# A change to a kernel

A Trainium2 kernel in raw Bass. Each change is traced through the code before it is run; then its result is given, and at the end why.

## The inputs

From the reference program:

~~~python
D_MODEL = 1024
BATCH = 1
SEQ = 512
DEPTH = 1
D_MIX = D_MODEL
D_A = D_MIX // 2
D_B = D_MIX - D_A
HEAD_A = 64
G_A = D_A // HEAD_A
HEAD_B = 64
H_B = D_B // HEAD_B
CHUNK = 128
DECAY_RANK = 64
ICLR_RANK = 64
LN_EPS = 1e-5
GN_EPS = 64e-5
ALPHA = (2 * DEPTH) ** 0.25
BETA = (8 * DEPTH) ** -0.25
N_COLS_A = 3 * D_A
N_COLS_B = 4 * D_B + DECAY_RANK + ICLR_RANK
N_COLS = N_COLS_A + N_COLS_B
DEPTH_2 = 2
N_MIXERS = 2
N_MLA = (DEPTH_2 + 1) // 2
N_HGRN = DEPTH_2 // 2
MLA_HEADS = 8
MLA_Q_LORA = 512
MLA_KV_LORA = 256
MLA_NOPE = 128
MLA_ROPE = 64
MLA_V = 128
ROPE_BASE = 10000.0
ATTN_BLOCK = 128
HGRN_HEADS = 8
HGRN_DK = D_MODEL // HGRN_HEADS
HGRN_DV = D_MODEL // HGRN_HEADS
HGRN_CHUNK = 32
D_FF = 4 * D_MODEL
EPS = 1e-6
_drawn_inputs = setup_inputs
def setup_inputs(seed=0):
    out = dict(first_inputs(seed))
    for name, value in second_inputs(seed + 1).items():
        if name != "x":
            out[name + "_2"] = value
    return out
def setup_inputs(seed=0):
    import zlib
    import numpy as np
    out = dict(_drawn_inputs(seed))
    spreads = {}
    factors = {'ln_v_g': 7.281,
     'ln_v_b': 28.845,
     'gn_g': 4.516,
     'gn_b': 3.895,
     'hgrn_lb_logits_2': 8.0,
     'b_spatial': 3.641}
    for name, (base, spread) in spreads.items():
        noise = np.random.default_rng([zlib.crc32(name.encode()), seed]).standard_normal(out[name].shape)
        drawn = base * np.exp(spread * noise) if base else spread * noise
        out[name] = __import__('jax').numpy.asarray(drawn.astype(out[name].dtype))
    for name, factor in factors.items():
        out[name] = (out[name] * factor).astype(out[name].dtype)
    return out
~~~

## The kernel

This version passes the check below. Parts that the changes do not touch are left out, as marked.

~~~python
from contextlib import ExitStack
import numpy as np
import concourse.bass as bass
from concourse import mybir
F32 = mybir.dt.float32
F32R = mybir.dt.float32r
I32 = mybir.dt.int32
ALU = mybir.AluOpType
ACT = mybir.ActivationFunctionType
AX = mybir.AxisListType.X
P = 128
def block_kernel(nc, x, c, w_ada, b_ada, w_in, mu_b, ln_v_g, ln_v_b, w_spatial, b_spatial, w0, w_up, a0, a_up,
# ... lines 13 to 15 left out
    T, D = x.shape[1], x.shape[2]
    KT = D // P
    TT = T // P
    DA = D // 2
    JA = DA // P
# ... lines 21 to 25 left out
    NQ = FF // D
# ... lines 27 to 36 left out
    with ctx:
# ... lines 38 to 43 left out
        def sem(name):
            return ctx.enter_context(nc.semaphore(name))
# ... lines 46 to 48 left out
        XH = at("resid", 24, [P, KT, T])
# ... lines 50 to 54 left out
        TMP = [at(f"tmp{n}", 120 + 2 * n, [P, T]) for n in range(6)]
        R1 = at("rstd_a", 132, [P, T])
        R2 = at("rstd_b", 134, [P, T])
        SQA = at("sum_sq", 136, [P, T])
        ONES = at("ones", 138, [P, P])
        IDENT = at("ident", 138.5, [P, P])
        BONES = at("head_ones", 139, [P, P])
        COL = at("cols", 139.5, [P, 192])
        MOD = at("mod", 140.25, [P, 24])
        SMALL = at("small", 140.375, [P, 96])
        CST = at("consts", 140.75, [P, 8])
        XTOK = at("x_tok", 72, [P, TT, D])
# ... lines 67 to 83 left out
        PR = at("p_shift", 106, [P, 2, T + 2])
# ... lines 85 to 102 left out
        S = at("state", 113.25, [P, JA, CH])
# ... lines 104 to 168 left out
        OTOK = at("out_tok", 88, [P, TT, D])
        PB = [ctx.enter_context(nc.psum_tensor(f"bank{n}", [P, 512], F32)) for n in range(8)]
        rows, col_of = [], {}
        for name, src, n in (("gains", norm_gains.rearrange("l a (k p) -> (l a k) p", p=P), 8 * KT),
                             ("b_ada", b_ada.rearrange("(k p) -> k p", p=P), 3 * KT),
# ... lines 174 to 193 left out
        n_rows = sum(r[2] for r in rows)
        def col(name, j=0, n=1, p0=0, p1=P):
            return COL[p0:p1, col_of[name] + j:col_of[name] + j + n]
        def gain(layer, which, k):
            return col("gains", (layer * 4 + which) * KT + k)
        A0 = 0
        B0 = A0 + 3 * JA
        O0 = B0 + 4 * JA + 1
# ... lines 202 to 205 left out
        G0 = F0 + 2 * KT * NQ
        W0 = G0 + 4 * HEADS
# ... lines 208 to 212 left out
        pos_loaded = sem("pos_loaded")
        ada_loaded = [sem("ada_loaded0"), sem("ada_loaded1")]
        w_loaded = [sem("w_loaded0"), sem("w_loaded1")]
# ... lines 216 to 222 stand in the diff
        gate_ready = sem("gate_ready")
        free = {n: sem("free_" + n) for n in ("a", "b", "o", "mi", "h", "mo", "f0", "g", "go", "f1")}
        v_turned = sem("v_turned")
# ... lines 226 to 229 left out
        p_copied, p_free, p_mixed = sem("p_copied"), sem("p_free"), sem("p_mixed")
# ... lines 231 to 253 left out
        mx_out, resid_ready = sem("mx_out"), sem("resid_ready")
        m_relu, m_hid, m_hidlo = sem("m_relu"), sem("m_hid"), sem("m_hidlo")
        nm_dev, pre_sq = sem("nm_dev"), sem("pre_sq")
        f_up, f_dn = [sem("free_up0"), sem("free_up1")], [sem("free_dn0"), sem("free_dn1")]
        g_vt, g_vc = sem("g_vt"), sem("g_vc")
# ... lines 259 to 264 stand in the diff
            step(0, 0, None, None)
            with engine.Fori(0, HEADS // 2 - 1) as g:
# ... lines 267 to 279 left out
        def rwkv_pipeline(engine, step):
            step(0, 0, None, None, None, None)
            step(1, 1, 0, 0, None, None)
            with engine.Fori(0, (NCH - 2) // 3) as g:
# ... lines 284 to 299 left out
        def _(sp):
            sp.dma_start(CSIL[:, 0:KT], c.rearrange("a (p j) -> (a p) j", j=KT)).then_inc(c_loaded, 16)
            for n in range(6):
                if n >= 2:
                    sp.wait_ge(ada_used, n - 1)
                if n == 4:
                    for j in range(2):
                        sp.dma_start(WR[:, j, :, :], w_in_v[:, :, j * P:(j + 1) * P]).then_inc(w_loaded[j], 16)
                sp.dma_start(ADA[:, n % 2], ada_v[:, :, n * T:(n + 1) * T]).then_inc(ada_loaded[n % 2], 16)
            def load(c0, src, r=0, kt=8, m=P):
                if c0 >= 2:
                    sp.wait_ge(w_lo, c0 - 1 + r)
                sp.dma_start(WR[:, c0 % 2, 0:kt, 0:m], src).then_inc(w_loaded[c0 % 2], 16)
            with sp.Fori(1, (O0 - 1) // 2) as i:
# ... lines 314 to 316 left out
            with sp.Fori(0, KT // 2) as i:
# ... lines 318 to 322 left out
            with sp.Fori(0, HEADS) as h:
# ... lines 324 to 327 left out
            with sp.Fori(0, KT // 2) as i:
                for s in range(2):
                    load(V0 + s, mla_o_v[:, :, bass.ds(i * 2 * P + s * P, P)], i * 2)
            def load_mlp(l, j0):
                with sp.Fori(0, NQ) as q:
                    with sp.Fori(0, KT // 2) as i:
                        for s in range(2):
                            load(j0 + s, w1_v[l][:, :, bass.ds(q * D + i * 2 * P + s * P, P)], q * 2 * KT + i * 2)
                    with sp.Fori(0, KT // 2) as i:
# ... lines 337 to 340 left out
            with sp.Fori(1, HEADS + 1) as h1:
                for j, part in enumerate((1, 0, 2, 3)):
                    load(G0 + j, hg_in_v[:, :, bass.ds(h1 * P + (part * D - P), P)], h1 * 4 - 4)
            with sp.Fori(0, KT // 2) as i:
# ... lines 345 to 353 stand in the diff
            gp.memset(IDENT[:, :], 0.0)
            gp.memset(BONES[:, :], 0.0)
# ... lines 356 to 362 left out
            gp.affine_select(out=IDENT[:, :], in_=IDENT[:, :], compare_op=ALU.not_equal, fill=1.0, base=0,
# ... lines 364 to 371 left out
            gp.nop().then_inc(const_ready, 1)
# ... lines 373 to 398 left out
            with gp.Fori(0, O0 // 2) as i:
# ... lines 400 to 438 left out
            gp.tensor_tensor(MSKSD[:, :], MSKS[:, :], MSKD[:, :], ALU.mult).then_inc(const_pool, 1)
# ... lines 440 to 444 left out
            gp.affine_select(out=CMASK[:, :], in_=CMASK[:, :], compare_op=ALU.is_ge, fill=NEG, base=0,
                             pattern=[[-1, P]], channel_multiplier=1).then_inc(const_pool, 1)
# ... lines 447 to 451 left out
            with gp.Fori(0, HEADS) as h:
# ... lines 453 to 456 left out
            with gp.Fori(0, KT // 2) as i:
                for s in range(2):
                    low(V0 + s, i * 2)
            with gp.Fori(0, NQ * KT) as i:
# ... lines 461 to 476 left out
            gp.nop().then_inc(const_pool, 1)
            for s in range(2):
                low(G0 + s)
            add_tile_squares(gp, 2)
            with gp.Fori(1, HEADS * 2) as i:
                for s in range(2):
                    low(G0 + s, i * 2)
            with gp.Fori(0, KT // 2) as i:
                for s in range(2):
                    low(W0 + s, i * 2)
            with gp.Fori(0, NQ * KT) as i:
# ... lines 488 to 490 left out
        def _(pe):
            def job(c0, r, fr, n, kt=8, m=P, hi=AH, lo=AL, k0=0, token_major=False, ready=None):
# ... lines 493 to 509 left out
                mm.then_inc(job_done, 1)
            def hold(*waits):
                waits = [(signal, pe.to_reg(n)) for signal, n in waits]
                pe.wait_ge(const_ready, 1)
# ... lines 514 to 541 stand in the diff
                for k in range(KT):
                    pe.wait_ge(act_lo, KT * USE[use] + k + 1)
                    for s in (c0 % 2, 1 - c0 % 2):
# ... lines 545 to 547 left out
                        if k == KT - 1:
                            mm.then_inc(job_done, 1)
            two_jobs(A0, free["a"], "in")
            for i in range(2, 2 * JA):
                job(A0 + i, 0, free["a"], i + 1)
                if i in (3, 4):
                    modulation(i + 1)
            with pe.Fori(0, JA // 2) as i:
                for s in range(2):
                    job(A0 + 2 * JA + s, i * 2, free["a"], i * 2 + s + 1 + 2 * JA)
            pe.wait_ge(v_gelu, 1)
            pe.wait_ge(gate_ready, 1)
            for j in range(JA):
                for t in range(TT):
                    mm = pe.transpose(PB[4 + j][:, t * P:(t + 1) * P], VFM[:, j, t * P:(t + 1) * P], IDENT[:, :])
                mm.then_inc(v_turned, 1)
            pe.wait_ge(wsp_masked, 1)
            for g in range(NH):
                mm = pe.transpose(PB[2 + g // 4][:, (g % 4) * P:(g % 4 + 1) * P], WSP[:, g, :], IDENT[:, :])
            mm.then_inc(wsp_t, 1)
            with pe.Fori(0, 2 * JA) as i:
                for s in range(2):
                    job(B0 + s, i * 2, free["b"], i * 2 + s + 1)
            job(O0 - 1, 0, free["b"], 4 * JA + 1)
# ... lines 572 to 721 left out
            def norm_sum():
                norms[0] += 1
                pe.wait_ge(nm_dve, norms[0])
                pe.matmul(PB[2][:, :], ONES[:, :], SQA[:, :], start=True, stop=True).then_inc(nm_pe, 1)
# ... lines 726 to 734 left out
            pe.wait_ge(const_pool, 2)
# ... lines 736 to 790 left out
            def mlp(l, j0, use):
# ... lines 792 to 807 left out
                with pe.Fori(1, NQ) as q:
# ... lines 809 to 816 left out
            def hgrn(n, o):
                if o is not None:
# ... lines 819 to 822 left out
                    for t in range(TT):
                        mm = pe.transpose(PB[3][:, t * P:(t + 1) * P], KDEC[:, t * P:(t + 1) * P], IDENT[:, :])
                    mm.then_inc(g_sc, 1)
                if o is None:
                    two_jobs(G0, free["g"], "hgrn")
                    norm_sum()
                elif n is not None:
                    job(G0, n * 4, free["g"], n * 4 + 1)
# ... lines 831 to 839 left out
                if n is not None and o is not None:
                    job(G0 + 1, n * 4, free["g"], n * 4 + 2)
# ... lines 842 to 852 left out
                if n is not None:
                    job(G0 + 2, n * 4, free["g"], n * 4 + 3)
                if o is not None:
                    pe.wait_ge(g_sq, o + 1)
                    pe.matmul(PB[7][:, :], ONES[:, :], OSQ[:, :], start=True, stop=True).then_inc(g_ss, 1)
                if n is not None:
                    job(G0 + 3, n * 4, free["g"], n * 4 + 4)
                    if o is not None:
                        pe.wait_ge(g_sd, o + 1)
                    pe.wait_ge(free["g"], n * 4 + 5)
                    for t in range(TT):
                        mm = pe.transpose(PB[7][:, t * P:(t + 1) * P], VF[:, t * P:(t + 1) * P], IDENT[:, :])
                    mm.then_inc(g_vt, 1)
            hgrn(0, None)
            with pe.Fori(1, HEADS) as h:
                hgrn(h, h - 1)
            hgrn(None, HEADS - 1)
# ... lines 870 to 882 stand in the diff
            act.dma_start(XTOK[:, :, :], x[0].rearrange("(t p) d -> p t d", p=P)).then_inc(x_loaded, 16)
            act.wait_ge(c_loaded, 16)
            act.activation(CSIL[:, KT:2 * KT], CSIL[:, 0:KT], ACT.Silu).then_inc(c_ready, 1)
            def high(c0, r=0, kt=8, m=P):
                act.wait_ge(w_loaded[c0 % 2], (c0 // 2 + 1) * 16 + r * 8)
                if c0 >= 2:
                    act.wait_ge(job_done, c0 - 1 + r)
# ... lines 890 to 896 stand in the diff
            for k in range(KT):
                act.activation(AH[:, k, :], XH[:, k, :], ACT.Identity, scale=MOD[:, KT + k:KT + k + 1],
                               bias=MOD[:, k:k + 1]).then_inc(act_hi, 1)
            act.sem_inc(free["a"], 2)
            for i in range(3 * JA):
                if i:
                    high(A0 + i + 1)
                act.wait_ge(job_done, A0 + i + 1)
                if i < JA:
                    act.activation(U[:, i, :], PB[(A0 + i) % 2][:, :], ACT.Gelu_apprx_tanh).then_inc(free["a"], 1)
                elif i < 2 * JA:
                    j = i - JA
                    act.activation(VFM[:, j, :], PB[(A0 + i) % 2][:, :], ACT.Gelu_apprx_tanh)\
                        .then_inc(free["a"], 1)
# ... lines 911 to 913 left out
                else:
                    act.activation(SG[:, i - 2 * JA, :], PB[(A0 + i) % 2][:, :], ACT.Silu).then_inc(free["a"], 1)
# ... lines 916 to 932 stand in the diff
            act.activation(PR[:, 0, 1:T + 1], PB[(O0 - 1) % 2][:, :], ACT.Copy).then_inc(p_copied, 1)
            act.wait_ge(p_mixed, 4 * JA + 1)
            act.activation(WAD[0:64, :], WAD[0:64, :], ACT.Tanh).then_inc(lr_tanh, 1)
            for j in range(JA):
                act.wait_ge(lr_done, j + 1)
                act.activation(SIG[:, j, :], PB[(6 + j) % 8][:, :], ACT.Sigmoid, bias=col("w0", j))
            act.drain()
            act.sem_inc(lr_sig, 1)
            for j in range(JA):
                act.wait_ge(lr_done, JA + j + 1)
                act.activation(ICL[:, j, :], PB[2 + j][:, :], ACT.Sigmoid, bias=col("a0", j))
# ... lines 944 to 958 left out
            def values(k):
                for half in range(2):
                    act.activation(VS[:, :, half * CH:(half + 1) * CH],
                                   RKVG[:, 2 * JA:3 * JA, bass.ds(k * CH, CH)], ACT.Copy)
                act.drain()
                act.sem_inc(ch_vs, 1)
            def step(k1, s1, k2, s2, k3, s3):
                if k1 is not None:
# ... lines 967 to 969 left out
                    for a in range(2):
                        rows_ = slice((1 - a) * CH, (2 - a) * CH)
                        act.activation(UV[s1][rows_, a::2, :],
                                       PB[6][rows_, :].rearrange("p (h d) -> p h d", d=HB)[:, a::2, :], ACT.Copy)
                    act.activation(BKT[s1][:, :, :].rearrange(flat), PB[5][:, :], ACT.Copy)
# ... lines 975 to 977 left out
                    act.activation(X1T[:, :, :].rearrange(flat), PB[2][:, 0:JA * CH], ACT.Copy).then_inc(pw_act, 1)
                    values(following(k1))
                if k2 is not None:
                    act.wait_ge(in_pe, k2 * 4 + 2)
                    act.activation(FMT[:, :, :].rearrange(flat), PB[5][:, 0:JA * CH], ACT.Copy)
                    act.activation(TDT[:, :, :].rearrange(flat), PB[6][:, 0:JA * CH], ACT.Copy)
                    act.drain()
                    act.sem_inc(in_act, 1)
                if k1 is not None:
                    act.wait_ge(mv_done, k1 + 1)
                    act.activation(ZS[s1][:, :, :].rearrange(flat), PB[0][:, 0:JA * CH], ACT.Copy).then_inc(mv_read, 1)
                if k1 is not None:
                    act.wait_ge(pw_pe, k1 * 4 + 2)
                    act.activation(X1T[:, :, :].rearrange(flat), PB[2][:, 0:JA * CH], ACT.Copy).then_inc(pw_act, 1)
                if k2 is not None:
                    act.wait_ge(in_pe, k2 * 4 + 3)
                    act.activation(F2[:, :, :].rearrange(flat), PB[5][:, 0:JA * CH], ACT.Copy).then_inc(in_act, 1)
# ... lines 995 to 999 left out
                if k1 is not None:
                    act.wait_ge(pw_pe, k1 * 4 + 3)
                    act.activation(X1T[:, :, :].rearrange(flat), PB[2][:, 0:JA * CH], ACT.Copy).then_inc(pw_act, 1)
# ... lines 1003 to 1010 left out
            for k in range(KT):
# ... lines 1012 to 1014 left out
                act.activation(AH[:, k, :], src, ACT.Copy).then_inc(act_hi, 1)
# ... lines 1016 to 1023 left out
            act.activation(R2[:, :], PB[2][:, :], ACT.Copy, scale=1.0 / D).then_inc(ln_act, 1)
# ... lines 1025 to 1030 left out
            def squares_of(src, n, ready, first):
                for k in range(n):
# ... lines 1033 to 1036 left out
                    act.activation(TMP[(squares[0] - 1) % 2][:, :], src[:, k, :], ACT.Square).then_inc(nm_act, 1)
# ... lines 1038 to 1042 left out
            def pre_norm(layer, which, use, c_next):
                high(c_next + 1)
                for k in range(KT):
                    act.wait_ge(resid_ready, use * KT + k + 1)
                    act.activation(AH[:, k, :], XH[:, k, :], ACT.Copy, scale=gain(layer, which, k))\
                        .then_inc(act_hi, 1)
                    act.activation(M[:, k, :], XH[:, k, :], ACT.Square).then_inc(pre_sq, 1)
# ... lines 1050 to 1064 left out
            for k in range(QL + KVL):
                act.wait_ge(cq_hi, k + 1)
                g = col("q_norm", k) if k < QL else col("kv_norm", k - QL)
                act.activation(CQH[:, k, :], CQ[:, k, :], ACT.Copy, scale=g).then_inc(cqh_ready, 1)
            act.sem_inc(h_q, 1)
            def step(n, sn, o, so, last=False):
# ... lines 1071 to 1077 left out
                def turned(q):
                    act.wait_ge(h_pt, o * TT + q + 1)
                    act.activation(PT[:, q % 2, 0:q + 1, :].rearrange("p b s -> p (b s)"),
                                   PB[4 + q % 2][:, 0:(q + 1) * P], ACT.Copy).then_inc(h_ptr, 1)
# ... lines 1082 to 1087 left out
                if n is not None:
                    act.wait_ge(job_done, n * 4 + H0 + 1)
                    act.activation(QN[sn][:, :], PB[H0 % 2][:, :], ACT.Copy).then_inc(h_q, 1)
# ... lines 1091 to 1099 left out
                if n is not None:
                    act.wait_ge(job_done, n * 4 + H0 + 3)
                    act.activation(KN[sn][:, :], PB[H0 % 2][:, :], ACT.Copy).then_inc(h_q, 1)
# ... lines 1103 to 1105 left out
                if n is not None:
                    act.wait_ge(job_done, n * 4 + H0 + 4)
                    act.activation(VM[sn][:, :, :].rearrange("p t d -> p (t d)"), PB[(H0 + 1) % 2][:, :], ACT.Copy)\
                        .then_inc(h_q, 1)
                if o is not None:
                    act.wait_ge(h_o, o + 1)
                    act.activation(AH[:, bass.ds(o, 1), :], PB[6][:, :].rearrange("p (a t) -> p a t", a=1), ACT.Copy)\
                        .then_inc(act_hi, 1)
            mla_pipeline(act, step)
            def mixer_out(c0, fr_count):
                for k in range(KT):
                    high(c0 + 1 + k)
# ... lines 1118 to 1120 left out
                    act.activation(TMP[(squares[0] - 1) % 2][:, :], M[:, k, :], ACT.Square).then_inc(nm_act, 1)
                deviation(D)
            mixer_out(V0, 0)
            def mlp(l, j0, use):
                act.sem_inc(f_up[l], 2)
                pre_norm(l, 2, use, j0)
                def up(q, first=False):
                    if first:
                        hidden(0, 0, 0)
                        high(j0 + 2)
                        hidden(0, 0, 1)
                    with act.Fori(1 if first else 0, KT // 2) as i:
                        for s in range(2):
                            high(j0 + 1 + s, q * 2 * KT + i * 2)
                            hidden(q, i, s)
                def hidden(q, i, s):
                    if True:
                        if True:
                            act.wait_ge(job_done, j0 + 1 + s + q * 2 * KT + i * 2)
                            act.wait_ge(m_hid, l * NQ * KT + q * KT + i * 2 + s + 1)
                            act.activation(TMP[2 + s][:, :], PB[(j0 + s) % 2][:, :], ACT.Relu)
# ... lines 1142 to 1144 left out
                            act.activation(HH[:, bass.ds(i * 2 + s, 1), :],
                                           TMP[2 + s][:, :].rearrange("p (a t) -> p a t", a=1), ACT.Square)\
                                .then_inc(m_relu, 1)
                def down(q):
                    with act.Fori(0, KT // 2) as i:
                        for s in range(2):
                            high(j0 + KT + 1 + s, q * 2 * KT + i * 2)
# ... lines 1152 to 1154 left out
                with act.Fori(1, NQ - 1) as q:
# ... lines 1156 to 1158 left out
                for k in range(KT):
                    c_next = j0 + 2 * KT * NQ - KT + k + 1
                    if c_next < NJ:
                        high(c_next)
# ... lines 1163 to 1165 left out
                    act.activation(TMP[(squares[0] - 1) % 2][:, :], M[:, k, :], ACT.Square).then_inc(nm_act, 1)
                deviation(D)
            act.wait_ge(lb_diff, 1)
            act.activation(LBS[:, HEADS:3 * HEADS], LBS[:, HEADS:3 * HEADS], ACT.Exp).then_inc(lb_exp, 1)
            mlp(0, F0, 1)
# ... lines 1171 to 1177 stand in the diff
                    act.activation(KDT[:, :, :].rearrange("p t d -> p (t d)"), PB[3][:, :], ACT.Copy)\
                        .then_inc(g_kt, 1)
# ... lines 1180 to 1189 stand in the diff
                    act.activation(QREL[:, :], LREL[:, :], ACT.Exp)
                    act.activation(KREL[:, :], LREL[:, :], ACT.Exp, scale=-1.0)
                    act.activation(KDEC[:, :], TG[0][:, :], ACT.Exp)
# ... lines 1193 to 1198 left out
                if o is not None:
                    act.wait_ge(g_out, o + 1)
                    act.activation(OG[:, :], PB[6][:, :], ACT.Copy)
# ... lines 1202 to 1204 left out
                if n is not None:
                    high(G0 + 4, n * 4)
# ... lines 1207 to 1210 left out
                if n is not None:
                    act.wait_ge(free["g"], n * 4 + 6)
# ... lines 1213 to 1215 left out
                if o is not None:
                    act.wait_ge(g_fin, o + 1)
                    act.activation(HH[:, bass.ds(o, 1), :], OG[:, :].rearrange("p (a t) -> p a t", a=1), ACT.Copy)\
                        .then_inc(act_hi, 1)
                if n is not None:
                    act.wait_ge(g_vt, n + 1)
                    act.activation(VG[:, :, :].rearrange("p t d -> p (t d)"), PB[7][:, :], ACT.Copy)\
                        .then_inc(g_vc, 1)
            hgrn(0, None)
            with act.Fori(1, HEADS) as h:
                hgrn(h, h - 1)
# ... lines 1227 to 1232 stand in the diff
                return ap.unsqueeze(2).broadcast_to([ap.shape[0], ap.shape[1], n])
            def bc1(ap, n):
                return ap.unsqueeze(1).broadcast_to([ap.shape[0], n, ap.shape[1]])
            def tt(out_, a, b, op):
                return dve.tensor_tensor(out_, a, b, op)
            def stt(out_, a, sc, b, op0, op1):
                return dve.scalar_tensor_tensor(out=out_, in0=a, scalar=sc, in1=b, op0=op0, op1=op1)
            def after(signal, n=1):
# ... lines 1241 to 1248 stand in the diff
                if n >= 2:
                    dve.wait_ge(ada_done, n - 1)
                for j in range(KT):
                    acc, w, cj = TMP[n % 2 * 2 + j % 2], ADA[:, n % 2, j, :], CSIL[:, KT + j:KT + j + 1]
                    if j < 2:
                        dve.tensor_scalar(acc[:, :], w, cj, None, MUL)
                    else:
                        if j % 2 == 0:
                            dve.drain()
                        stt(acc[:, :], w, cj, acc[:, :], MUL, ADD)
# ... lines 1259 to 1268 stand in the diff
            for k in range(KT):
                t = TMP[4 + k % 2]
                dve.tensor_scalar(t[:, :], XH[:, k, :], MOD[:, KT + k:KT + k + 1], MOD[:, k:k + 1], MUL, ADD)
                dve.drain()
                dve.wait_ge(act_hi, k + 1)
                tt(AL[:, k, :], t[:, :], AH[:, k, :].bitcast(F32), SUB).then_inc(act_lo, 1)
            weigh(4)
            weigh(5)
# ... lines 1277 to 1282 stand in the diff
                                PB[4 + j][:, :].rearrange("p (t f) -> p t f", t=TT))
            dve.drain()
            dve.tensor_reduce(SMALL[:, 0:32], VTOK[:, :, :], AX, ADD)
# ... lines 1286 to 1292 left out
            dve.tensor_reduce(SMALL[:, 32:64], VSQ[:, :, :], AX, ADD).then_inc(v_ms, 1)
# ... lines 1294 to 1302 left out
            tt(vt, vt, bc1(LVB[:, :], TT), ADD).then_inc(v_ready, 1)
            dve.wait_ge(wsp_t, 1)
# ... lines 1305 to 1313 stand in the diff
                stt(dst, TMP[4 + s][:, :], mu, PR[:, s, 1:T + 1], MUL, ADD)
                dve.drain()
                dve.sem_inc(p_free, 1)
                dve.sem_inc(p_mixed, 1)
            for i in range(4 * JA):
                dve.wait_ge(p_copied, i + 1)
                mix(i % 2, RKVG[:, i, :], col("mu", i))
            dve.wait_ge(p_copied, 4 * JA + 1)
            mix(0, WAD[:, :], col("mu", 4 * JA))
            dve.wait_ge(u_ready, 1)
            for j in range(JA):
                dve.wait_ge(sp_done, j + 1)
                t = TMP[4 + j % 2]
                tt(t[:, :].rearrange("p (c t) -> p c t", c=TT), PB[2 + j][:, :].rearrange("p (c t) -> p c t", c=TT),
                   bc1(BSP[:, j, :], TT), ADD)
# ... lines 1329 to 1334 left out
            for j in range(JA):
                dve.tensor_scalar(KKN[:, j, :], K_[:, j, :], col("k_k", j), None, MUL)
# ... lines 1337 to 1339 left out
            for j in range(JA):
                dve.tensor_tensor_scan(CS[:, j, :], RSET[:, :], SIG[:, j, :], 0.0, MUL, ADD)
# ... lines 1342 to 1344 left out
            for j in range(JA):
                t = TMP[4 + j % 2]
                dve.tensor_scalar(t[:, :], ICL[:, j, :], 1.0, col("k_a", j), SUB, MUL)
                dve.drain()
                stt(K_[:, j, :], t[:, :], 1.0, K_[:, j, :], ADD, MUL)
            dve.drain()
            dve.wait_ge(kk_ss, 1)
            for j in range(JA):
                stt(SQB[:, j, :], R_[:, j, :], col("r_k", j), K_[:, j, :], MUL, MUL)
            after(rk_ready)
            dve.wait_ge(kk_sd, 1)
            dve.reciprocal(HST[:, :], HST[:, :])
            after(kk_rs)
# ... lines 1358 to 1366 left out
            tt(ID2[:, :], IDENT[:, 0:CH], IDENT[:, CH:P], ADD)
            dve.wait_ge(g_silu, 1)
            dve.wait_ge(const_pool, 1)
# ... lines 1370 to 1486 left out
            dve.sem_inc(free["o"], 2)
            for k in range(KT):
                dve.wait_ge(job_done, O0 + k + 1)
                stt(M[:, k, :], PB[(O0 + k) % 2][:, :], MOD[:, 2 * KT + k:2 * KT + k + 1], XH[:, k, :], MUL, ADD)\
                    .then_inc(free["o"], 1)
# ... lines 1492 to 1504 left out
            dve.sem_inc(free["mi"], 2)
            def residual_tiles(r, new_tile, layer, which):
                for k in range(KT + 2):
# ... lines 1508 to 1512 left out
                    if 1 <= k <= KT:
                        dve.sem_inc(resid_ready, 1)
# ... lines 1515 to 1523 left out
            def add_squares(n):
                for k in range(n):
# ... lines 1526 to 1530 left out
                    else:
                        tt(SQA[:, :], SQA[:, :], t[:, :], ADD).then_inc(nm_sq, 1)
                    dve.drain()
                dve.sem_inc(nm_dve, 1)
            def inverse(dst):
                devs[0] += 1
                dve.wait_ge(nm_dev, devs[0])
                dve.reciprocal(dst[:, :], R2[:, :])
                dve.drain()
# ... lines 1540 to 1570 left out
            for k in range(QL + KVL):
# ... lines 1572 to 1581 left out
                dve.wait_ge(job_done, I0 + k + 1)
                tt(CQ[:, k, :], PB[(I0 + k) % 2][:, :], R1[:, :], MUL)
                dve.drain()
                dve.sem_inc(free["mi"], 1)
# ... lines 1586 to 1588 left out
            dve.wait_ge(job_done, H0)
# ... lines 1590 to 1609 left out
            dve.wait_ge(const_pool, 2)
            def step(n, sn, o, so, last=False):
# ... lines 1612 to 1635 left out
                if n is not None:
                    dve.wait_ge(job_done, n * 4 + H0 + 2)
# ... lines 1638 to 1649 left out
            def read_mixer(c0, fr):
                dve.sem_inc(fr, 2)
                for k in range(KT):
                    dve.wait_ge(job_done, c0 + k + 1)
# ... lines 1654 to 1661 left out
            def one_square(k):
# ... lines 1663 to 1667 left out
                else:
                    tt(SQA[:, :], SQA[:, :], t[:, :], ADD).then_inc(nm_sq, 1)
                dve.drain()
            read_mixer(V0, free["mo"])
            n = HEADS
            l0, l1 = col("lb", 0, n), col("lb", n, n)
# ... lines 1674 to 1677 left out
            after(lb_diff)
            add_to_residual(0, 1, 0, 2)
            def mlp(l, j0):
# ... lines 1681 to 1683 left out
                def up(q):
                    with dve.Fori(0, KT // 2) as i:
                        for s in range(2):
                            n = l * NQ * KT + q * KT + i * 2 + s
                            dve.wait_ge(m_relu, n * 2 + 1)
                            tt(TMP[4 + s][:, :], TMP[2 + s][:, :], TMP[2 + s][:, :], MUL)
                            after(m_hid)
                            dve.wait_ge(m_relu, n * 2 + 2)
                            tt(HL[:, bass.ds(i * 2 + s, 1), :], TMP[4 + s][:, :].rearrange("p (a t) -> p a t", a=1),
                               HH[:, bass.ds(i * 2 + s, 1), :].bitcast(F32), SUB).then_inc(m_hidlo, 1)
                def down(q, first):
                    with dve.Fori(0, KT // 2) as i:
                        for s in range(2):
                            dve.wait_ge(job_done, q * 2 * KT + i * 2 + j0 + KT + s + 1)
# ... lines 1698 to 1701 left out
                            else:
                                tt(m, ps, m, ADD).then_inc(f_dn[l], 1)
# ... lines 1704 to 1707 left out
                inverse(R1)
                tt(R1[:, :], R1[:, :], R1[:, :], MUL)
                dve.drain()
                with dve.Fori(1, NQ - 1) as q:
# ... lines 1712 to 1714 left out
                for k in range(KT):
                    dve.wait_ge(job_done, j0 + 2 * KT * NQ - KT + k + 1)
                    tt(M[:, k, :], PB[(j0 + k) % 2][:, :], M[:, k, :], ADD).then_inc(f_dn[l], 1)
                    dve.drain()
                    tt(M[:, k, :], M[:, k, :], R1[:, :], MUL)
                    after(mx_out)
# ... lines 1721 to 1724 left out
                if l == 0:
                    dve.sem_inc(free["g"], 2)
                    add_to_residual(0, 3, 1, 0)
# ... lines 1728 to 1734 stand in the diff
            dve.reciprocal(LBS[:, 0:n], LBS[:, 0:n])
            dve.drain()
            tt(LBS[:, n:2 * n], LBS[:, n:2 * n], LBS[:, 0:n], MUL)
            tt(LBS[:, 2 * n:3 * n], LBS[:, 2 * n:3 * n], LBS[:, 0:n], MUL)
            dve.drain()
            tt(LBS[:, 2 * n:3 * n], LBS[:, n:2 * n], LBS[:, 2 * n:3 * n], ADD)
            dve.drain()
            tt(LBS[:, 0:n], LBS[:, 2 * n:3 * n], LBS[:, n:2 * n], SUB)
# ... lines 1743 to 1748 stand in the diff
                    dve.wait_ge(job_done, n * 4 + G0 + j + 1)
                    tt(dst[:, :], PB[(G0 + j) % 2][:, :], R1[:, :], MUL).then_inc(free["g"], 1)
                if o is not None:
                    dve.wait_ge(const_pool, 3)
# ... lines 1753 to 1755 left out
                if n is not None:
# ... lines 1757 to 1761 left out
                    dve.tensor_scalar(FG[:, :], FG[:, :], LBH[:, 1:2], LBH[:, 0:1], MUL, ADD)
                    after(g_f)
                    dve.tensor_scalar(KG[:, :], FG[:, :], -1.0, 1.0, MUL, ADD)
                if o is not None:
                    dve.wait_ge(g_inc, o + 1)
                    for k in range(T // HC - 1):
# ... lines 1768 to 1770 left out
                        else:
                            stt(ST[:, k + 1, :], ST[:, k, :], EBL[:, k:k + 1], ps, MUL, ADD).then_inc(g_st, 1)
                        dve.drain()
                if n is not None:
                    dve.wait_ge(g_ln, n + 1)
                    dve.tensor_tensor_scan(BG[:, :], HRST[:, :], TG[2][:, :], 0.0, MUL, ADD)
# ... lines 1777 to 1781 left out
                    after(g_diff)
# ... lines 1783 to 1785 left out
                    after(g_ops)
                    scaled(2, VF)
                if o is not None:
# ... lines 1789 to 1791 left out
                    stt(OG[:, :], OG[:, :], col("o_norm"), OSD[:, :], MUL, MUL)
# ... lines 1793 to 1795 left out
                    after(g_fin)
# ... lines 1797 to 1803 left out
            with dve.Fori(1, HEADS) as h:
                hgrn(h, h - 1)
            hgrn(None, HEADS - 1)
            his[0] += 8
            dve.drain()
# ... lines 1809 to 1818 stand in the diff
       'mla_w_in_2', 'mla_q_norm_2', 'mla_kv_norm_2', 'mla_w_uq_2', 'mla_w_ukv_2', 'mla_w_o_2', 'hgrn_w_in_2',
       'hgrn_lb_logits_2', 'hgrn_o_norm_2', 'hgrn_w_o_2', 'mlp_w1_2', 'mlp_w2_2']
# ... lines 1821 to 1834 left out
~~~

## The check

Each version is built for the chip and then run in the instruction-level simulator with its race detector on. The run must end, and the outputs must be finite and agree with the reference within bounds. A version can fail by a data race, a semaphore race, a deadlock, NaN or inf, wrong values, a read of memory that it has not written, or a refusal by the build. The simulator fills memory that was never written with NaN and refuses most reads of bytes that still belong to an earlier tile. The race detector takes semaphore waits and drains, with what follows from them, as order. Queue order serves between TensorE's matmuls and transposes, except in the row-tile case below; on another engine it does not order a compute instruction's write after an earlier compute instruction's read, whatever the distance. It also counts as data races, when nothing orders them, two engines on one PSUM bank and 32-partition quadrant, reads included; two matmuls from different row tiles of one tiling mode into one bank and quadrant; and two Pool instructions in which different Q7 cores both read or both write the same 16 partitions, the cores being counted from each operand's start partition. A wait on an engine's compute instruction covers its earlier compute instructions. Most reads of SBUF or PSUM bytes last written under another tensor's name are refused, padding included.

## Change 1, to the kernel above

~~~diff
--- before.py
+++ after.py
@@ -216,7 +216,7 @@
         w_hi, w_lo = sem("w_hi"), sem("w_lo")
         job_done = sem("job_done")
         act_hi, act_lo = sem("act_hi"), sem("act_lo")
-        const_ready, const_pool, colz = sem("const_ready"), sem("const_pool"), sem("cols_ready")
+        const_ready, const_pool = sem("const_ready"), sem("const_pool")
         x_turned, x_read, par_turned = sem("x_turned"), sem("x_read"), sem("par_turned")
         ada_used, ada_part = sem("ada_used"), sem("ada_part")
         c_ready, ada_done, mod_ready = sem("c_ready"), sem("ada_done"), sem("mod_ready")
@@ -259,6 +259,7 @@
         g_silu3, g_f, g_ln, g_diff, g_exp, g_ops, g_sc, g_at, g_kt, g_inc, g_st, g_out, g_sq, g_ss, g_sd, g_fin = (
             sem("g_" + n) for n in ("silu3", "f", "ln", "diff", "exp", "ops", "sc", "at", "kt", "inc", "st", "out",
                                     "sq", "ss", "sd", "fin"))
+        out_h = sem("out_h")
         out_t, out_r, stored = sem("out_t"), sem("out_r"), sem("stored")
         block = ctx.enter_context(nc.Block())
         def mla_pipeline(engine, step):
@@ -345,9 +346,12 @@
                 for s in range(2):
                     load(W0 + s, hg_o_v[:, :, bass.ds(i * 2 * P + s * P, P)], i * 2)
             load_mlp(1, E0)
-            sp.wait_ge(out_r, TT * 2)
-            sp.dma_start(out[0].rearrange("(t p) d -> p t d", p=P), OTOK[:, :, :]).then_inc(stored, 16)
-            sp.wait_ge(stored, 16)
+            out_v = out[0].rearrange("(t p) d -> p t d", p=P)
+            sp.wait_ge(out_h, TT)
+            sp.dma_start(out_v[:, :, 0:T], OTOK[:, :, 0:T]).then_inc(stored, 16)
+            sp.wait_ge(out_r, TT)
+            sp.dma_start(out_v[:, :, T:2 * T], OTOK[:, :, T:2 * T]).then_inc(stored, 16)
+            sp.wait_ge(stored, 32)
         @block.gpsimd
         def _(gp):
             gp.memset(ONES[:, :], 1.0)
@@ -514,28 +518,29 @@
                 for signal, n in waits:
                     pe.wait_ge(signal, n)
             pe.wait_ge(const_ready, 1)
+            def modulation(n):
+                pe.wait_ge(ada_part, n + 1)
+                for b in range(4):
+                    for a in range(2):
+                        mm = pe.matmul(PB[6][:, 4 * n + b:4 * n + b + 1], TMP[n % 2 * 2 + a][:, b * P:(b + 1) * P],
+                                       ONES[:, 0:1], start=(a == 0), stop=(a == 1))
+                mm.then_inc(ada_done, 1)
+            modulation(0)
+            modulation(1)
             pe.wait_ge(par_loaded, 16 * sum(1 for r in rows if r[0]))
             for t in range(2):
                 mm = pe.transpose(PB[7][:, t * P:(t + 1) * P], ROWS[:, t, :], IDENT[:, :])
             mm.then_inc(par_turned, 1)
             pe.wait_ge(x_loaded, 16)
             for k in range(KT):
-                if k == 7:
-                    pe.wait_ge(colz, 1)
+                if k >= 6:
+                    pe.wait_ge(x_read, k - 5)
                 for t in range(TT):
-                    mm = pe.transpose(PB[k][:, t * P:(t + 1) * P], XTOK[:, t, k * P:(k + 1) * P], IDENT[:, :])
+                    mm = pe.transpose(PB[k % 6][:, t * P:(t + 1) * P], XTOK[:, t, k * P:(k + 1) * P], IDENT[:, :])
                 mm.then_inc(x_turned, 1)
+            modulation(2)
+            modulation(3)
             pe.wait_ge(x_read, KT)
-            def modulation(n):
-                pe.wait_ge(ada_part, n + 1)
-                for b in range(4):
-                    col_ps = PB[7 if n < 4 else 6][:, 4 * n + b:4 * n + b + 1]
-                    for a in range(2):
-                        mm = pe.matmul(col_ps, TMP[n % 2 * 2 + a][:, b * P:(b + 1) * P], ONES[:, 0:1],
-                                       start=(a == 0), stop=(a == 1))
-                mm.then_inc(ada_done, 1)
-            for n in range(4):
-                modulation(n)
             def two_jobs(c0, fr, use):
                 pe.wait_ge(w_lo, c0 + 2)
                 pe.wait_ge(fr, 2)
@@ -870,13 +875,11 @@
             eight_jobs(W0, free["go"], "hgrn_o", hi=HH, lo=HL)
             norm_sum()
             mlp(1, E0, "mlp1")
-            pe.wait_ge(resid_ready, 5 * KT)
-            for t in range(TT):
-                if t:
-                    pe.wait_ge(out_r, 2 * t)
-                for k in range(KT):
-                    mm = pe.transpose(PB[2 + k // 4][:, (k % 4) * P:(k % 4 + 1) * P], XH[:, k, t * P:(t + 1) * P],
-                                      IDENT[:, :])
+            for k in range(KT):
+                pe.wait_ge(resid_ready, 4 * KT + k + 1)
+                for t in range(TT):
+                    mm = pe.transpose(PB[2 * t + k // 4][:, (k % 4) * P:(k % 4 + 1) * P],
+                                      XH[:, k, t * P:(t + 1) * P], IDENT[:, :])
                 mm.then_inc(out_t, 1)
         @block.scalar
         def _(act):
@@ -890,7 +893,7 @@
                 act.activation(WH[:, c0 % 2, 0:kt, 0:m], WR[:, c0 % 2, 0:kt, 0:m], ACT.Copy).then_inc(w_hi, 1)
             for k in range(KT):
                 act.wait_ge(x_turned, k + 1)
-                act.activation(XH[:, k, :], PB[k][:, :], ACT.Copy).then_inc(x_read, 1)
+                act.activation(XH[:, k, :], PB[k % 6][:, :], ACT.Copy).then_inc(x_read, 1)
             high(0)
             high(1)
             act.wait_ge(mod_ready, 1)
@@ -916,17 +919,21 @@
             act.drain()
             act.sem_inc(u_ready, 1)
             act.sem_inc(free["b"], 2)
+            def shifted(i, s):
+                high(B0 + 1 + s, i * 2)
+                act.wait_ge(job_done, B0 + 1 + s + i * 2)
+                act.wait_ge(p_free, i * 2 + s + 1)
+                act.activation(PR[:, s, 1:T + 1], PB[(B0 + s) % 2][:, :], ACT.Copy).then_inc(p_copied, 1)
+                act.drain()
+                act.sem_inc(free["b"], 1)
+            shifted(0, 0)
             act.wait_ge(v_ms, 1)
             act.activation(SMALL[:, 64:96], SMALL[:, 32:64], ACT.Sqrt, scale=1.0 / HB, bias=CST[:, 0:1])\
                 .then_inc(v_sd, 1)
-            with act.Fori(0, 2 * JA) as i:
+            shifted(0, 1)
+            with act.Fori(1, 2 * JA) as i:
                 for s in range(2):
-                    high(B0 + 1 + s, i * 2)
-                    act.wait_ge(job_done, B0 + 1 + s + i * 2)
-                    act.wait_ge(p_free, i * 2 + s + 1)
-                    act.activation(PR[:, s, 1:T + 1], PB[(B0 + s) % 2][:, :], ACT.Copy).then_inc(p_copied, 1)
-                    act.drain()
-                    act.sem_inc(free["b"], 1)
+                    shifted(i, s)
             high(O0)
             act.wait_ge(job_done, O0)
             act.wait_ge(p_free, 4 * JA + 1)
@@ -1171,7 +1178,10 @@
             pre_norm(1, 0, 2, G0)
             deviation(D)
             def hgrn(n, o):
-                if n is not None and o is not None:
+                if o is None:
+                    high(G0 + 2)
+                    high(G0 + 3)
+                elif n is not None:
                     high(G0 + 1, n * 4)
                 if o is not None:
                     act.wait_ge(g_sc, o + 1)
@@ -1180,10 +1190,12 @@
                 if n is not None:
                     act.wait_ge(free["g"], n * 4 + 3)
                     act.activation(FG[:, :], TG[2][:, :], ACT.Sigmoid).then_inc(g_silu3, 1)
-                    high(G0 + 2, n * 4)
+                    if o is not None:
+                        high(G0 + 2, n * 4)
                     act.wait_ge(g_f, n + 1)
                     act.activation(TG[2][:, :], FG[:, :], ACT.Ln).then_inc(g_ln, 1)
-                    high(G0 + 3, n * 4)
+                    if o is not None:
+                        high(G0 + 3, n * 4)
                     act.wait_ge(free["g"], n * 4 + 4)
                     act.activation(QG[:, :], TG[1][:, :], ACT.Silu).then_inc(g_silu3, 1)
                     act.wait_ge(g_diff, n + 1)
@@ -1227,6 +1239,11 @@
             hgrn(None, HEADS - 1)
             mixer_out(W0, 2 * KT)
             mlp(1, E0, 3)
+            for a in range(2):
+                act.wait_ge(out_t, KT // 2 * (a + 1))
+                for t in range(TT if a == 0 else TT // 2):
+                    act.activation(OTOK[:, t, a * T:(a + 1) * T], PB[2 * t + a][:, :], ACT.Copy)\
+                        .then_inc(out_h if a == 0 else out_r, 1)
         @block.vector
         def _(dve):
             def bc(ap, n):
@@ -1241,8 +1258,6 @@
                 dve.drain()
                 dve.sem_inc(signal, n)
             MUL, ADD, SUB = ALU.mult, ALU.add, ALU.subtract
-            dve.wait_ge(par_turned, 1)
-            dve.tensor_copy(COL[:, 0:n_rows], PB[7][:, 0:n_rows]).then_inc(colz, 1)
             dve.wait_ge(c_ready, 1)
             def weigh(n):
                 dve.wait_ge(ada_loaded[n % 2], 16 * (n // 2 + 1))
@@ -1259,10 +1274,14 @@
                 dve.drain()
                 dve.sem_inc(ada_used, 1)
                 dve.sem_inc(ada_part, 1)
-            for n in range(4):
-                weigh(n)
+            weigh(0)
+            weigh(1)
+            dve.wait_ge(par_turned, 1)
+            dve.tensor_copy(COL[:, 0:n_rows], PB[7][:, 0:n_rows])
+            weigh(2)
+            weigh(3)
             dve.wait_ge(ada_done, 4)
-            tt(MOD[:, 0:2 * KT], PB[7][:, 0:2 * KT], col("b_ada", 0, 2 * KT), ADD)
+            tt(MOD[:, 0:2 * KT], PB[6][:, 0:2 * KT], col("b_ada", 0, 2 * KT), ADD)
             dve.drain()
             dve.tensor_scalar(MOD[:, KT:2 * KT], MOD[:, KT:2 * KT], 1.0, None, ADD).then_inc(mod_ready, 1)
             dve.drain()
@@ -1277,6 +1296,8 @@
             dve.wait_ge(ada_done, 6)
             tt(MOD[:, 2 * KT:3 * KT], PB[6][:, 2 * KT:3 * KT], col("b_ada", 2 * KT, KT), ADD).then_inc(gate_ready, 1)
             dve.tensor_scalar(XH[:, :, :], XH[:, :, :], ALPHA, None, MUL)
+            dve.memset(PR[:, :, 0:1], 0.0)
+            after(p_free, 2)
             for j in range(JA):
                 dve.wait_ge(v_turned, j + 1)
                 dve.tensor_copy(VTOK[:, :, :].rearrange("p (t g) d -> p t (g d)", t=TT)[:, :, j * P:(j + 1) * P],
@@ -1305,9 +1326,6 @@
             for a in range(2):
                 dve.tensor_copy(WSPT[:, 4 * a:4 * a + 4, :].rearrange("p g t -> p (g t)"), PB[2 + a][:, :])
             after(wsp_r)
-            dve.wait_ge(x_read, KT)
-            dve.memset(PR[:, :, 0:1], 0.0)
-            after(p_free, 2)
             def mix(s, dst, mu):
                 tt(TMP[4 + s][:, :], PR[:, s, 0:T], PR[:, s, 1:T + 1], SUB)
                 dve.drain()
@@ -1728,7 +1746,6 @@
                 else:
                     add_to_residual(1, 3, None, None)
             mlp(0, F0)
-            inverse(R1)
             dve.wait_ge(lb_exp, 1)
             tt(LBS[:, 0:n], LBS[:, n:2 * n], LBS[:, 2 * n:3 * n], ADD)
             dve.drain()
@@ -1743,6 +1760,7 @@
             dve.drain()
             dve.tensor_scalar(LBS[:, n:2 * n], LBS[:, 0:n], -1.0, 1.0, MUL, ADD)
             dve.drain()
+            inverse(R1)
             dve.wait_ge(const_pool, 3)
             def hgrn(n, o):
                 def scaled(j, dst):
@@ -1809,10 +1827,9 @@
             read_mixer(W0, free["go"])
             add_to_residual(1, 1, 1, 2)
             mlp(1, E0)
-            for t in range(TT):
-                dve.wait_ge(out_t, t + 1)
-                for a in range(2):
-                    dve.tensor_copy(OTOK[:, t, a * T:(a + 1) * T], PB[2 + a][:, :]).then_inc(out_r, 1)
+            dve.wait_ge(out_t, KT)
+            for t in range(TT // 2, TT):
+                dve.tensor_copy(OTOK[:, t, T:2 * T], PB[2 * t + 1][:, :]).then_inc(out_r, 1)
     return nc
 INS = ['x', 'c', 'w_ada', 'b_ada', 'w_in', 'mu_b', 'ln_v_g', 'ln_v_b', 'w_spatial', 'b_spatial', 'w0', 'w_up', 'a0',
        'a_up', 'k_k', 'k_a', 'r_k', 'gn_g', 'gn_b', 'w_out', 'ln_g', 'ln_b', 'positions_2', 'norm_gains_2',
~~~

### Trace

1. Hunks in order.
- Semaphores: `colz` goes, `out_h` arrives.
- sp: one store becomes two column halves, gated by `out_h` at 4 and `out_r` at 4; `stored` ends at 32.
- pe start: `modulation(0)` and `(1)` come before the parameter transposes, `(2)` and `(3)` after the x transposes, and all use PB[6]. The x transposes use PB[k % 6].
- pe tail: per-tile `resid_ready` waits, banks 2t + k//4, `out_t` once per k.
- act: XH is copied from PB[k % 6]; `shifted(0, 0)` precedes the `v_ms` wait; two `high` calls move for the first hgrn head; OTOK copies are added.
- dve: the COL copy sits between weighs, MOD reads PB[6], the PR memset is earlier, the `x_read` wait is removed, `inverse(R1)` is later, and only two OTOK copies remain.

2. Start-up, can it deadlock? DVE runs `weigh(0)` and `weigh(1)`, needing only `c_ready` and `ada_loaded`. SP loads n=2 after `ada_used` 1, which `weigh(0)` supplies. PE `modulation(0)` and `(1)` wait `ada_part` 1 and 2, then PE turns the rows and raises `par_turned`, on which DVE waits only then. `weigh(2)` waits `ada_done` 1 and `weigh(3)` waits 2, both already raised by PE. `modulation(2)` waits `ada_part` 3. No cycle. TMP[0..1] is rewritten by `weigh(2)` only after `ada_done` 1, so PE has read it.

3. Start-up banks. x transposes at k=0..5 write PB[0]..PB[5]; k=6 writes PB[0] after `x_read` 1, and k=7 writes PB[1] after `x_read` 2. ACT reads the same `PB[k % 6]` after `x_turned` k+1. Rows use PB[7], which DVE reads after `par_turned` while PE works in banks 0 to 6. The next printed use of PB[7], the V transpose at j=3, follows `gate_ready`, raised after that DVE read.
PB[6] holds columns 4n..4n+3. Each column's `start` pair finishes before the next begins; the Trainium skill's PSUM page says `first_mm` clears bits, not data, so finished columns keep their values. DVE reads columns 0:16 after `ada_done` 4. `modulation(4)` needs `ada_part` 5, raised by `weigh(4)` behind that read and its drains. Columns 16:24 are read after `ada_done` 6. No bank overlap.

4. Does DVE read XH before ACT has written it? Formerly all modulations followed `pe.wait_ge(x_read, KT)`, so `ada_done` 4 implied XH complete. Now PE has waited only `x_read` 2 before `modulation(3)`. DVE's loop starts with `dve.tensor_scalar(t[:, :], XH[:, k, :], ...)` ahead of `dve.wait_ge(act_hi, k + 1)`.
For k=0 only XH[0] is read, and `x_read` 2 covers tiles 0 and 1 through PE and `ada_done`. Then DVE waits `act_hi` 1, on an ACT instruction issued after all eight XH copies; a wait on a compute instruction covers the engine's earlier compute instructions. So k=1, the middle k=4 and k=7 read written tiles. The margin is one tile, and it holds.

5. Without `colz`, is COL ready? DVE's `tt(MOD..., col("b_ada"...))` follows the copy with the drains of `weigh(2)` and `weigh(3)` between. ACT's column reads come after `mod_ready`, a later DVE instruction. The address of ROWS is left out, so whether TMP writes by `weigh(0)` could touch it before the row transposes cannot be formed.

6. The early PR memset. PR runs from 106 KiB for 2*514*4 = 4112 bytes. The memset follows `gate_ready`; by then `weigh(5)` has waited for its load and drained its ADA reads, so an ADA underneath would be finished with. The removed `x_read` wait also kept later DVE writes off XTOK (72 to 88); `act_hi` 8 now covers that, since it follows ACT's copies, which follow `x_turned` 8.
Bytes of VTOK, VSQ and VFM are in left-out lines. If one lay on PR, an early ACT write would damage it; nothing printed places one there.

7. `shifted` by hand. B0 = 12. ACT's loop ends with `high(12)`; `shifted(0, 0)` calls `high(13)`, waits `job_done` 13 and `p_free` 1. `p_free` is 2 from the early `after(p_free, 2)`, before DVE waits `v_turned`. Job 12 needs V transposes (`v_gelu`, `gate_ready`) and `wsp_masked`, none printed as awaiting `v_sd`.
ACT then waits `v_ms`; PE raised `v_turned` before its B jobs, so DVE can proceed. `shifted(0, 1)` waits `job_done` 14 and `p_free` 2. The loop from i=1 waits `p_free` 3, from the first `mix`; i=7, s=1 waits 16, from the fourteenth `mix`. Job 14 reuses PB[0] at `free["b"]` 3, which is 2 + `shifted(0, 0)`, after its drain. Order and counts match the old loop.

8. The first hgrn head. `deviation(D)` on ACT depends on `norm_sum`, which PE issues after `two_jobs(G0)`. Hence `high(G0+2)` (wait `job_done` G0+1) and `high(G0+3)` (G0+2) find both jobs finished. `gp` takes lows in the sequence G0, G0+1, tile squares, G0+2, G0+3, as before. Later heads take the guarded `high` calls in their old places; with n None all are skipped. No weight is converted twice.
`inverse(R1)` moved behind the LBS arithmetic still precedes DVE's R1 uses and ends in a drain. `lb_exp` was raised by ACT before `mlp(0)`, so no cycle.

9. Output banks. k=0..3 writes banks 0, 2, 4, 6; k=4..7 writes 1, 3, 5, 7. ACT at `out_t` 4 reads the even banks while PE writes odd ones. At `out_t` 8 PE has finished: ACT reads PB[1] and PB[3], DVE PB[5] and PB[7]. Earlier readers: DVE's last reads of PB[0] and PB[1] precede the final residual; ACT's norm read of PB[2] precedes `nm_dev`, on which `inverse` waits before the residual. Hgrn readers of the others lie earlier still. No collision.

10. Is XH[k] final at `resid_ready` 4*KT+k+1? Four `add_to_residual` calls and one earlier use give the old total 40. The printed `if 1 <= k <= KT: dve.sem_inc(resid_ready, 1)` raises one per tile without looking at `layer`. `pre_norm` reads XH[k] at `use * KT + k + 1`, the same numbering.
The new early access is ACT writing OTOK (88 to 104 KiB) at `out_t` 4 while DVE may still read M for tiles 4..7. M's address is left out. With WR, WH and WL, 8 KiB each, fitting below XH at 24, and AH and AL of 16 KiB each able to follow it to 72, M fits at 72 to 88, clear of OTOK; this is a likely layout, not a printed one. HH and HL readers are done through `job_done`.

11. Stores. All four `out_h` increments are ACT's, all needed by the wait of 4. `out_r` gets two from ACT and two from DVE, and the wait of 4 needs all. `stored` is awaited only at 32, the sum of both DMAs. Columns 0:512 and 512:1024 of `out` are disjoint, every OTOK byte is written under that name first, and PSUM reads are by ACT and DVE only.

12. Forecast: the riskiest printed access is DVE's XH[0] read, closed by `pe.wait_ge(x_read, k - 5)` at k=7 and then by `dve.wait_ge(act_hi, k + 1)`. No printed line gives a fault. The remaining doubt is the hidden placement of M, ROWS and the V buffers. A pass is expected, with a data race as the chief alternative.

Verdict before the run: it passes the check (chance of passing: 77 in 100).

### Result

The version failed with a data race.

~~~text
RaceCondition: Single-core race (core 0)
READ(resid_52) without proper synchronization with prior op WRITE(resid_52) which is Activation instruction #5, but this READ is only synchronized with Activation instructions through #4.
Prior Instruction I-5353 : ACT Activation wait:S[x_turned]>=3 out=[dt.float32@resid_52_set+1024:[[4096, 128], [1, 512]]] in=[dt.float32@bank2_set:[[512, 128], [1, 512]], 0, 1, 0] func=ActivationFunctionType.Copy  update:S[x_read]++1
Current Instruction I-5371 : ACT Activation out=[dt.float32r@act_high_53_set+1024:[[4096, 128], [1, 512]]] in=[dt.float32@resid_52_set+1024:[[4096, 128], [1, 512]], dt.float32@mod_71_set+2:[[24, 128], [1, 1]], dt.float32@mod_71_set+10:[[24, 128], [1, 1]], 0] func=ActivationFunctionType.Identity  update:S[act_hi]++1
~~~

## Trying a fix

The message names two ACT instructions: the write of `resid` at +1024, tile k=2, is ACT #5, and the Identity activation into AH reads that tile synchronized only through #4. Both offsets are 2 * 512. ACT waits `mod_ready`, which DVE raises after `ada_done` 4. PE used to pass `pe.wait_ge(x_read, KT)` before any modulation; now `modulation(3)` stands behind `pe.wait_ge(x_read, k - 5)`, at most 2 at k=7. That covers XH[0] and XH[1] only. Moving `modulation(2)` and `modulation(3)` above the full wait set it off. Step 4 examined DVE's reads, not ACT's own read after write. ACT must know its eight copies complete: a wait for `x_read` KT before the AH loop does so for k=2..7 and leaves PE's new order alone. DVE's reads from k=1 on stay behind `act_hi`.

~~~diff
--- before.py
+++ after.py
@@ -897,4 +897,5 @@
             high(0)
             high(1)
+            act.wait_ge(x_read, KT)
             act.wait_ge(mod_ready, 1)
             for k in range(KT):
~~~

Eight XH copies each raise `x_read` once, so the wait for 8 needs all of them and orders every AH read after its write. The copies precede the wait and need only `x_turned`, whose PE side waits no later ACT work, so no deadlock arises. DVE's k=0 read is covered through PE's `x_read` 2. What remains is a second fault behind this one, likeliest in the hidden placement of M or the V buffers against the earlier PR and OTOK writes. Chance of passing: 82 in 100.

The patched version passed the check.

The pass confirms that the missing order on ACT was the fault the check found; the patched version was not run on a chip. The added wait for `x_read` 8 cures it: before it, ACT had no order of its own for tiles 2 to 7. On PE, `modulation(0)` to `modulation(3)` all stay ahead of `pe.wait_ge(x_read, KT)`. The patch's "AH read" is the read of XH in the loop that writes AH; the first of these now also waits for the last copy. The other hunks were not tested alone.

## Why change 1 failed

The check's rule decides: waits and drains are order, ACT's queue is not. Before the change `pe.wait_ge(x_read, KT)` preceded every modulation, so `mod_ready` implied all the copies. Chip harm is unclear: the Trainium skill's VectorE page reports stale same-engine reads, one of a ScalarE accumulator, but one intervening DVE op removed the staleness, and here copies and `high` calls intervene.

The trace in hindsight. Step 4 stopped halfway. It saw that PE "has waited only `x_read` 2 before `modulation(3)`", then tested that margin only for DVE's `tensor_scalar`. Its conclusion "The margin is one tile, and it holds" is sound for that reader. It never asked whether ACT, which issued the copies, needed order for its own reads.

The printed ACT code showed that it did: `high(0)`, `high(1)` and `act.wait_ge(mod_ready, 1)` stand between the copies and the reads of `XH[:, k, :]`, and the ACT lines from the copies to those reads hold no drain and no wait on `x_read`.

Step 5 relied on `mod_ready` for ACT's COL reads but did not ask what it covers for the XH reads that directly follow that wait. Step 12 therefore misnamed DVE's access as the riskiest, and its "No printed line gives a fault" is false. The `x_read` values in step 3 hold, and they were enough to find the first unordered tile.

To carry over. When a change moves or weakens a wait such as `pe.wait_ge(x_read, KT)`, list every access that was ordered through it, the writing engine's own later reads included, and carry the new count through the semaphore chain to each.
